# A change to a kernel

A Trainium2 kernel in raw Bass. Each change is traced through the code before it is run; then its result is given, and at the end why.

## The inputs

From the reference program:

~~~python
D_MODEL = 1024
BATCH = 1
SEQ = 512
DEPTH = 2
DEC_BATCH = 8
DEC_SEQ = 8
PAST_LEN = 4096
PAGE_SIZE = 128
D_MIX = D_MODEL
D_CONV = D_MIX // 4
CONV_WIDTH = 31
N_GDN_HEADS = 4
GDN_HEAD_DIM = D_MIX // (2 * N_GDN_HEADS)
D_GDN = N_GDN_HEADS * GDN_HEAD_DIM
GDN_CONV = 4
GDN_CHUNK = 64
D_LRU = D_MIX - D_CONV - D_GDN
N_LRU_BLOCKS = 4
LRU_BLOCK = D_LRU // N_LRU_BLOCKS
LRU_CONV = 4
LRU_C = 8.0
D_FF = 2816
N_EXPERTS = 8
TOP_K = 2
D_FF_EXPERT = 1408
MOE_BLOCK = 128
N_DENSE_LAYERS = (DEPTH + 1) // 2
N_MOE_LAYERS = DEPTH // 2
EPS = 1e-6
IN_SIZES = (D_CONV, D_CONV, 3 * D_GDN, D_GDN, N_GDN_HEADS, N_GDN_HEADS, D_LRU, D_LRU)
D_IN = sum(IN_SIZES)
kernel_name = 'hybrid_conv_gdn_rglru_adaln_step'
~~~

The reference program's inputs, by name, type and shape:

~~~text
x_prompt: float32 [1, 512, 1024]
x_sample: float32 [8, 8, 1024]
c_prompt: float32 [1, 1024]
c_sample: float32 [8, 1024]
state_conv_a: float32 [2, 8, 30, 256]
state_conv_qkv: float32 [2, 8, 3, 1536]
state_delta: float32 [2, 8, 4, 128, 128]
state_conv_lru: float32 [2, 8, 3, 256]
state_lru: float32 [2, 8, 256]
w_ada: float32 [2, 1024, 6144]
b_ada: float32 [2, 6144]
norm1: float32 [2, 1024]
norm2: float32 [2, 1024]
w_in: float32 [2, 1024, 3080]
w_out: float32 [2, 1024, 1024]
conv_a_w: float32 [2, 31, 256]
conv_a_b: float32 [2, 256]
ln_a_g: float32 [2, 256]
ln_a_b: float32 [2, 256]
conv_qkv_w: float32 [2, 4, 1536]
gdn_a_log: float32 [2, 4]
gdn_dt_bias: float32 [2, 4]
gdn_norm: float32 [2, 128]
conv_lru_w: float32 [2, 4, 256]
conv_lru_b: float32 [2, 256]
lru_w_a: float32 [2, 4, 64, 64]
lru_b_a: float32 [2, 256]
lru_w_i: float32 [2, 4, 64, 64]
lru_b_i: float32 [2, 256]
lru_lambda: float32 [2, 256]
lru_norm: float32 [2, 256]
ffn_wg: float32 [1, 1024, 2816]
ffn_wu: float32 [1, 1024, 2816]
ffn_wd: float32 [1, 2816, 1024]
router_w: float32 [1, 1024, 8]
router_b: float32 [1, 8]
moe_wg: float32 [1, 8, 1024, 1408]
moe_wu: float32 [1, 8, 1024, 1408]
moe_wd: float32 [1, 8, 1408, 1024]
final_norm: float32 [1024]
~~~

## The kernel

This version passes the check below. Parts that the changes do not touch are left out, as marked.

~~~python
from contextlib import ExitStack
import concourse.bass as bass
from concourse import mybir
F32 = mybir.dt.float32
U32 = mybir.dt.uint32
F32R = mybir.dt.float32r
ALU = mybir.AluOpType
ACT = mybir.ActivationFunctionType
AX_X = mybir.AxisListType.X
P = 128
L = 2
TP = 512
NB = 8
NS = 8
TS = NB * NS
T = TP + TS
HN = T // 2
HP = TP - HN
G9 = NB + 1
D = 1024
KD = D // P
M_ADA = 6 * KD
M_IN = 24
FF = 22
NE = 8
FE = 11
H = 4
WA = 31
WQ = 4
EPS = 1e-6
RING = 4
SLOT = FE * P
WK = KD * P
# ... lines 34 to 38 left out
CAP = 256
ROUNDS = 3
NPASS = ROUNDS * NE
CW = WQ - 1 + TP + NB * (WQ - 1 + NS)
SO = WQ - 1 + TP
CA = WA - 1 + TP + NB * (WA - 1 + NS)
AO = WA - 1 + TP
A_VAL, A_GATE, LRU_X, LRU_G, QKV, ZT = 0, 2, 4, 6, 8, 20
LEVELS = 7
SLEVELS = 3
NCH = 5
C_ID, C_TRI, C_BTRI, C_BONE, C_BM, C_IOTA, C_LVL = 0, 128, 256, 320, 384, 392, 400
C_SLOT = C_LVL + LEVELS * P
# ... lines 52 to 54 left out
for _name, _w in (("b_ada", M_ADA), ("norm1", KD), ("norm2", KD), ("conv_a_w", 2 * WA), ("conv_qkv_w", 12 * WQ),
                  ("conv_lru_w", 2 * WQ), ("conv_a_b", 2), ("ln_a_g", 2), ("ln_a_b", 2), ("conv_lru_b", 2),
                  ("lru_b_a", 2), ("lru_b_i", 2), ("lru_lambda", 2), ("lru_norm", 2), ("gdn_norm", 1),
                  ("a_log", H), ("dt_bias", H)):
# ... lines 59 to 74 stand in the diff
        _f += _nf
        _t += _nt
LOG1P = [1.0 / (2 * i + 1) for i in range(9, 0, -1)]
def build(nc, io):
    ctx = ExitStack()
    with ctx:
        sb = lambda name, shape, dt=F32: ctx.enter_context(nc.sbuf_tensor(name, shape, dt))
        sem = lambda name: ctx.enter_context(nc.semaphore(name))
        xT = sb("xT", [P, KD, T])
        hT = sb("hT", [P, KD, T])
        ring_f = sb("ring", [P, RING3 * SLOT])
        RS = sb("RS", [P, T])
        EPSC = sb("EPSC", [P, 2])
        SQ = sb("SQ", [P, 2, T])
        CO = sb("CO", [P, C_END])
        ONES = sb("ONES", [P, P])
        PA = sb("PA", [P, L, PCOLS])
        CT = sb("CT", [P, KD, G9])
# ... lines 93 to 102 left out
        SM = sb("SM", [P, 16, NCH * H])
# ... lines 104 to 116 left out
        PG = sb("PG", [P, NCH, 2, NPASS + 1])
        GS = sb("GS", [P, 2])
        with ExitStack() as mixers:
            mb_ = lambda name, shape: mixers.enter_context(nc.sbuf_tensor(name, shape, F32))
            PJ = mb_("PJ", [P, M_IN * CW])
            UA = mb_("UA", [P, 2, CA])
            QC = mb_("QC", [P, 12, T])
            XA = mb_("XA", [P, 2, T])
# ... lines 125 to 131 left out
            MROW = mb_("MROW", [G9, 2, P])
# ... lines 133 to 142 left out
        SG_ = sb("SG_", [P, NCH, CAP], F32R)
        SGT = sb("SGT", [P, 2, T], F32R)
        UH, UL = sb("UH", [P, RING3, WK], F32R), sb("UL", [P, RING3, WK], F32R)
# ... lines 146 to 151 stand in the diff
        raw3 = lambda s, w: ring_f[:, s * SLOT:s * SLOT + w]
        hf = hT[:].rearrange("p k t -> p (k t)")
        AF = hf[:, 0:2 * T].rearrange("p (b t) -> p b t", b=2)
        BR = hf[:, 2 * T:4 * T].rearrange("p (a t) -> p a t", a=2)
        JUNK = hf[:, 4 * T:5 * T]
# ... lines 157 to 161 left out
        w4 = lambda i: wk(i).rearrange("p (h c) -> p h c", h=H)
        lw = lambda i: PJ[:, work0 + i * 2 * T:work0 + (i + 1) * 2 * T].rearrange("p (c t) -> p c t", c=2)
        ident, tri = CO[:, C_ID:C_ID + P], CO[:, C_TRI:C_TRI + P]
# ... lines 165 to 167 left out
        par = lambda name, l, i=0, w=1: PA[:, l, PC[name][0] + i:PC[name][0] + i + w]
        pv_s = lambda ap: ap.rearrange("p (b s) -> p b s", s=NS)
# ... lines 170 to 176 stand in the diff
            pg_ready pool_own q_silu qg_ready r_ready rhs_ready rows_out rs_sqrt s_ready sc_pe silu_z
            sm_mask sm_pe sm_upd small_exp small_exp2 small_ready small_tanh sp_exp sp_zero sq_ready
# ... lines 179 to 181 left out
        S = {n: sem(n) for n in names}
# ... lines 183 to 185 left out
        free_m, free_s = [S["free_m0"], S["free_m1"]], [S["free_s0"], S["free_s1"]]
        block = ctx.enter_context(nc.Block())
        def slot_of(f0, s):
            return (f0 + s) % RING
        def wait_landed(eng, f0, s, j):
            eng.wait_ge(landed[(f0 + s) % RING], (j + ((f0 + s) // RING + 1)) * 16)
        @block.sync
        def _(sp):
# ... lines 194 to 196 left out
            def stream(src, f0, nf, rnd, guard=True):
                with sp.Fori(0, nf // rnd) as j:
                    for s in range(rnd):
                        if guard:
                            sp.wait_ge(S["w_used"], j * rnd + (f0 + s - RING + 1))
                        sp.dma_start(ring[:, slot_of(f0, s), :], src(j, s)).then_inc(landed[slot_of(f0, s)], 16)
            for l in range(L):
# ... lines 204 to 221 stand in the diff
                            g = hv * G3 + i
                            src, w = (io["ffn_gu"][hv * 2 * FE + i], WK) if i < 2 * FE else (io["ffn_dn"][hv, i - 2 * FE], SLOT)
                            fill3(src, w, g, g - 2 if g > 2 else None)
                    for i in range(AHEAD):
                        fill3(io["ffn_gu"][i], WK, 2 * G3 + i, 2 * G3 + i - 2)
                    sp.wait_ge(S["wl_ready"], B_MOE)
                else:
                    sp.wait_ge(S["nr_ready"], 1)
                    rounds = sp.value_load(NR[0:1, 0:1], min_val=1, max_val=ROUNDS)
                    with sp.Fori(0, rounds) as rd:
                        with sp.Fori(0, NE) as e:
                            for i in range(GX):
                                src = io["moe_gu"][e, i] if i < 2 * FE else io["moe_dn"][e, i - 2 * FE]
# ... lines 235 to 241 left out
        def chunk(n):
            return (slice(n * P, n * P + P), P, LEVELS) if n < 4 else (slice(TP, T), TS, SLEVELS)
        BANK_P, BANK_T = (6, 4), (7, 0)
        pair = lambda ap: ap.rearrange("p (a h c) -> p a h c", a=2, h=2)
        tg = lambda g: pair(wk(9 + g))
# ... lines 247 to 265 stand in the diff
                        pe.wait_ge(S["conv_a"], 2 * l + c + 1)
                        src = XA[:, c, :]
# ... lines 268 to 276 stand in the diff
            mm(PB[7][0:TS, 80:84], btri, g[0:TS, 16:20], start=True, stop=True)
            mm(PB[7][:, 84:100], ONES[:], g[:, 0:16], start=True, stop=True)
            mm(PB[7][0:TS, 100:104], bone, g[0:TS, 16:20], start=True, stop=True)
# ... lines 280 to 302 stand in the diff
                q = NCH * l + n
                b4 = lambda i, rows=P, w=P: PB[i][0:rows, 0:H * w].rearrange("p (h c) -> p h c", h=H)
                kT = lambda hh: QC[:, H + hh, tok]
                qT = lambda hh: QC[:, hh, tok]
                pe.wait_ge(S["q_silu"], 12 * (l + 1))
# ... lines 308 to 385 left out
                else:
                    for b in range(NB):
# ... lines 388 to 390 left out
                        for hh in range(H):
                            end = mm(b4(6 + b % 2)[:, hh, :], w4(7 + b % 2)[0:TS, hh, :], w4(13)[0:TS, hh, :], start=True, stop=True)
# ... lines 393 to 400 stand in the diff
            pe.matmul(out, a[0], b[1], start=False, stop=False)
            return pe.matmul(out, a[1], b[0], start=False, stop=last)
        def ffn_pe(pe, l):
            t0 = TILE["ffn", l]
# ... lines 405 to 424 left out
        def router_pe(pe, l):
            mm = pe.matmul
            for n in range(NCH):
                tok = slice(n * P, min((n + 1) * P, T))
# ... lines 429 to 433 left out
            for n in range(NCH):
                tok = slice(n * P, min((n + 1) * P, T))
# ... lines 436 to 532 left out
        def _(pe):
# ... lines 534 to 541 left out
            def tile_mms(slot, b, nk, rhs, first=True, last=True, k0=0):
                for k in range(nk):
                    w = ring[:, slot, k * P:(k + 1) * P]
                    a, z = first and k == 0, last and k == nk - 1
                    mm(PM[b][:, 0:HN], w, rhs(k0 + k)[:, 0:HN], start=a, stop=z)
                    end = mm(PS[b][:, 0:HN], w, rhs(k0 + k)[:, HN:T], start=a, stop=z)
                end.then_inc(S["w_used"], 1)
# ... lines 549 to 557 stand in the diff
                            wait_landed(pe, f0, per * s + i, j * per)
                            ada_mms(pe, slot_of(f0, per * s + i), (na * s + i) % 2)
                        wait_landed(pe, f0, per * s + na, j * per)
                        if not (peeled and t0 + s < 2):
                            wait_free(s % 2, j * 2 + (t0 + s) // 2)
# ... lines 563 to 572 stand in the diff
                norm_sums(2 * l)
                if l == 0:
                    pe.wait_ge(S["c_act"], 1)
                    pe.wait_ge(S["rs_sqrt"], 2)
                    for i in range(ADA_FIRST):
                        wait_landed(pe, 0, i, 0)
                        ada_mms(pe, i % RING, i % 2)
                        if i > 0:
                            ada_turn(pe, (i - 1) % 2, i, slice((i - 1) * G9, i * G9))
# ... lines 582 to 595 stand in the diff
                gemm(l, "out", KD, h)
# ... lines 597 to 601 left out
                else:
# ... lines 603 to 613 stand in the diff
            fn(SM[:, 12, 0:H], par("a_log", l, 0, H), ACT.Exp).then_inc(S["small_tanh"], 1)
# ... lines 615 to 623 stand in the diff
                for a in range(2):
                    act.wait_ge(S["lru_g_pe"], 4 * l + 2 * c + a + 1)
# ... lines 626 to 631 stand in the diff
            act.wait_ge(S["small_ready"], 4 * l + 3)
            fn(SM[:, 6, :], SM[:, 4, :], ACT.Exp).then_inc(S["small_exp2"], 1)
            fn(SM[:, 8, :], SM[:, 7, :], ACT.Exp).then_inc(S["small_exp2"], 1)
            fn(SM[:, 9, :], SM[:, 5, :], ACT.Exp).then_inc(S["small_exp2"], 1)
            fn(ELS[:], ELS[:], ACT.Exp).then_inc(S["small_exp2"], 1)
            for c in range(2):
# ... lines 638 to 650 stand in the diff
            act.wait_ge(S["yc_pe"], l + 1)
# ... lines 652 to 673 stand in the diff
                for hh in range(H):
                    e = fn(w4(1)[0:m, hh, :], b4(1, m)[:, hh, :], ACT.Copy, scale=SM[0:m, 2, n * H + hh:n * H + hh + 1])
                e.then_inc(S["tr_evac"], 1)
                act.wait_ge(S["mat_pe"], q + 1)
                fn(w4(3)[:, :, 0:m], b4(4, P, m), ACT.Exp).then_inc(S["eg_ready"], 1)
# ... lines 679 to 686 left out
                if n == 4:
                    act.wait_ge(S["ks_pe"], q + 1)
                    fn(w4(11)[:, :, 0:m], b4(1, P, m), ACT.Copy).then_inc(S["ks_copied"], 1)
                act.wait_ge(S["vn_pe"], q + 1)
                fn(w4(13)[0:m], b4(2, m), ACT.Copy).then_inc(S["vn_copied"], 1)
                act.wait_ge(S["o_pe"], q + 1)
# ... lines 693 to 721 stand in the diff
            if last_use is not None:
                act.wait_ge(S["w3_used"], last_use)
            act.activation(high, raw, ACT.Copy).then_inc(S["wh_ready"], 1)
        def ffn_act(act, l):
            fn, t0, q = act.activation, TILE["ffn", l], 2 * l + 1
# ... lines 727 to 802 left out
        def _(act):
            fn = act.activation
            def squares(q):
# ... lines 806 to 812 left out
                for k in range(KD):
                    if KD * q + k >= 2:
                        act.wait_ge(S["sq_used"], KD * q + k - 1)
                    fn(SQ[:, k % 2, :], xT[:, k, :], ACT.Square).then_inc(S["sq_ready"], 1)
            def root(q):
# ... lines 818 to 826 stand in the diff
                for k in range(KD):
                    act.wait_ge(S["h_mul"], KD * q + k + 1)
                    fn(hT[:, k, 0:TP], hT[:, k, 0:TP], ACT.Identity, scale=AM[:, q, k, 0:1], bias=MOD[:, l, 3 * KD * w + k, 0:1]).then_inc(S["h_main"], 1)
# ... lines 830 to 834 left out
            for l in range(L):
                squares(2 * l)
                root(2 * l)
                if l == 0:
                    for i in range(ADA_FIRST):
                        row_out(i % 2, i + 1)
# ... lines 841 to 848 stand in the diff
                    act.wait_ge(S["w_used"], f0 + per * (s + 1))
                    func = ACT.Copy if s < 2 else ACT.Tanh
                    smp = pj[:, s, SO:CW].rearrange("p (b c) -> p b c", c=WQ - 1 + NS)[:, :, WQ - 1:]
# ... lines 852 to 870 stand in the diff
                if l % 2 == 0:
# ... lines 872 to 876 left out
        def mixer_dve(dve, l, then, log1p_steps, modulation):
            t0 = TILE["in", l]
# ... lines 879 to 886 left out
            def conv(dst, src, so, width, w, bias, last_sem):
                step = width - 1 + NS
                for k in range(width):
                    smp = src[:, so:].rearrange("p (b c) -> p b c", c=step)[:, :, k:k + NS]
# ... lines 891 to 909 left out
            for c in range(2):
                dve.wait_ge(free_s[c], t0 // 2 + 3)
                o = PC["conv_lru_w"][0] + c * WQ
                conv(XL[:, c, :], pj[:, LRU_X + c, :], SO, WQ, PA[:, l, o:o + WQ], par("conv_lru_b", l, c), S["conv_l"])
            for i in range(12):
                dve.wait_ge(free_s[i % 2], (t0 + QKV + i) // 2 + 1)
# ... lines 916 to 922 stand in the diff
            sm = lambda i: SM[:, i, :]
            v3 = lambda i: SM[:, i, :].rearrange("p (n h) -> p n h", h=H)
            b3 = lambda ap: ap.unsqueeze(1).broadcast_to([P, NCH, H])
            then(dve.tensor_tensor(v3(10), ABt[:, :, H:2 * H], b3(par("dt_bias", l, 0, H)), ALU.add))
            dve.scalar_tensor_tensor(sm(0), sm(10), -1.0, sm(10), ALU.mult, ALU.min).then_inc(S["ab_gates"], 1)
# ... lines 928 to 933 left out
            dve.tensor_scalar(sm(2), sm(11), 0.5, 0.5, ALU.mult, ALU.add).then_inc(S["small_ready"], 1)
            dve.tensor_tensor(GSEL[:], SM[0:TS, 3, 16:20].unsqueeze(1).broadcast_to([TS, NB, H]),
# ... lines 936 to 943 stand in the diff
                ins = dve.tensor_tensor(XA[:, c, :], XA[:, c, :], RS[:], ALU.mult)
                ins.then_inc(S["ln_done"], 1)
# ... lines 946 to 979 left out
            for c in range(2):
                then(dve.tensor_tensor(hs[:, c, 0:TP], hs[:, c, 0:TP], pj[:, LRU_G + c, SO - TP:SO], ALU.mult))
                gs = pj[:, LRU_G + c, SO:CW].rearrange("p (b c) -> p b c", c=WQ - 1 + NS)[:, :, WQ - 1:]
                dve.tensor_tensor(pv_s(hs[:, c, TP:T]), pv_s(hs[:, c, TP:T]), gs, ALU.mult).then_inc(S["lru_scan"], 1)
            dve.wait_ge(S["lru_scan"], 2 * (l + 1))
            dve.wait_ge(S["yc_sqrt"], l + 1)
            then(dve.reciprocal(RS[:], RS[:]))
# ... lines 987 to 998 stand in the diff
                b4 = lambda i, rows=P, w=P: PB[i][0:rows, 0:H * w].rearrange("p (h c) -> p h c", h=H)
                col = lambda i, hh, rows=m: SM[0:rows, i, n * H + hh:n * H + hh + 1]
# ... lines 1001 to 1007 stand in the diff
                mb = lambda ap: ap.unsqueeze(1).broadcast_to([m, H, m])
                dve.wait_ge(S["eg_ready"], q + 1)
                dd, uu, qd = w4(4)[0:m, :, 0:m], w4(5)[0:m, :, 0:m], w4(6)[0:m, :, 0:m]
# ... lines 1011 to 1017 stand in the diff
                mb2 = lambda ap: ap.unsqueeze(1).broadcast_to([m, 2, m])
                def um_level(v):
                    dve.tensor_tensor(w4(7 + v % 2)[0:m, :, 0:m], uu, mb(lvl(v, m)), ALU.mult).then_inc(S["um_ready"], 1)
# ... lines 1021 to 1039 left out
                src = b4(1, m)
                if n < 4:
                    dve.wait_ge(S["ks_pe"], q + 1)
                else:
                    dve.wait_ge(S["ks_tr"], l + 1)
                    src = b4(5, m)
                for hh in range(H):
                    ins = dve.scalar_tensor_tensor(w4(12)[0:m, hh, :], src[:, hh, :], col(15, hh), w4(1)[0:m, hh, :], ALU.mult, ALU.add)
# ... lines 1048 to 1074 left out
        def ffn_dve(dve, l, residual_at):
            t0, q = TILE["ffn", l], 2 * l + 1
            for k in range(KD):
                dve.wait_ge(S["hh_ready"], k + 1)
                dve.tensor_tensor(HL[:, k, :], hT[:, k, :], f32(HH[:, k, :]), ALU.subtract).then_inc(S["hl_ready"], 1)
# ... lines 1080 to 1240 left out
        def _(dve):
            own = [0]
            def then(ins):
                own[0] += 1
                ins.then_inc(S["dve_own"], 1)
                dve.wait_ge(S["dve_own"], own[0])
# ... lines 1247 to 1256 left out
            def modulation(b):
                dve.wait_ge(S["mod_pe"], ADA_BATCH[b + 1])
                for l in range(L):
                    lo, hi = max(ADA_BATCH[b], l * M_ADA), min(ADA_BATCH[b + 1], (l + 1) * M_ADA)
                    if lo < hi:
                        w = hi - lo
                        tiles = PB[4][:, (lo - ADA_BATCH[b]) * G9:(hi - ADA_BATCH[b]) * G9].rearrange("p (m g) -> p m g", g=G9)
                        lo -= l * M_ADA
                        then(dve.tensor_tensor(MOD[:, l, lo:lo + w], tiles, par("b_ada", l, lo, w).unsqueeze(2).broadcast_to([P, w, G9]), ALU.add))
                for q in [q for q in range(2 * L) if MOD_BATCH[q] == b + 1]:
                    l, w = q // 2, q % 2
                    then(dve.scalar_tensor_tensor(AM[:, q], MOD[:, l, KD * (3 * w + 1):KD * (3 * w + 2), :], 1.0,
                                                  par(f"norm{w + 1}", l, 0, KD).unsqueeze(2).broadcast_to([P, KD, G9]), ALU.add, ALU.mult))
                dve.sem_inc(S["mod_done"], 1)
# ... lines 1271 to 1287 left out
            def residual_at(l, b, m, g0):
# ... lines 1289 to 1293 left out
                dve.tensor_tensor(pv_s(tmp), pv_s(PS[b][:, HP:HN]), gm[:, 1:G9].unsqueeze(2).broadcast_to([P, NB, NS]), ALU.mult).then_inc(free_s[b], 1)
                return xm, tmp
            dve.memset(ONES[:], 1.0).then_inc(S["ones_ready"], 1)
# ... lines 1297 to 1303 stand in the diff
            lam = PA[:, :, o:o + 2]
# ... lines 1305 to 1311 left out
                then(dve.tensor_scalar(LM[:, :, 6 + a, :], PA[:, :, o:o + 2], 0.5, None, ALU.mult))
# ... lines 1313 to 1329 stand in the diff
                else:
# ... lines 1331 to 1334 left out
        def _(pool):
            own = [0]
            def then(ins):
                own[0] += 1
                ins.then_inc(S["pool_own"], 1)
                pool.wait_ge(S["pool_own"], own[0])
            for l in range(L):
# ... lines 1342 to 1378 left out
                for n in range(NCH):
                    tok, m, _ = chunk(n)
# ... lines 1381 to 1425 left out
def _layout(np, a):
    x = np.concatenate([a["x_prompt"][0], a["x_sample"].reshape(TS, D)], 0)
    feat = lambda v: np.moveaxis(v.reshape(*v.shape[:-1], -1, P), -1, 0)
    w_in = a["w_in"]
# ... lines 1430 to 1451 left out
        "w_ada": _tiles(np, a["w_ada"]).reshape(L * M_ADA, P, KD * P), "w_in": _tiles(np, w24).reshape(L, M_IN, P, KD * P),
        "w_out": _tiles(np, a["w_out"]).reshape(L, KD, P, KD * P),
# ... lines 1454 to 1462 left out
_OUT = {"y": (P, KD, T), "n_a": (L, P, 2, NB, WA - 1), "n_ap": (L, P, 2, WA - 1), "n_q": (L, P, 14, G9, WQ - 1),
        "n_l": (L, P, 2 * G9), "n_dp": (L, P, H, P), "n_d": (L, P, NB, H, P)}
def kernel(**inputs):
# ... lines 1466 to 1470 left out
    io = {k: nc.dram_tensor("in_" + k, v.shape, F32, kind="ExternalInput").ap() for k, v in arrays.items()}
    io.update({k: nc.dram_tensor("out_" + k, s, F32, kind="ExternalOutput").ap() for k, s in _OUT.items()})
# ... lines 1473 to 1485 left out
~~~

## The check

Each version is built for the chip and then run in the instruction-level simulator with its race detector on. The run must end, and the outputs must be finite and agree with the reference within bounds. A version can fail by a data race, a semaphore race, a deadlock, NaN or inf, wrong values, a read of memory that it has not written, or a refusal by the build. The simulator fills memory that was never written with NaN and refuses most reads of bytes that still belong to an earlier tile.

## Change 1, to the kernel above

~~~diff
--- before.py
+++ after.py
@@ -59,16 +59,19 @@
     PC[_name] = (_n, _w)
     _n += _w
 PCOLS = _n
-ADA_FIRST = 2 * KD
-ADA_IN, ADA_OUT = (2, 1), (0, 1)
-ADA_BATCH = (0, ADA_FIRST, ADA_FIRST + ADA_IN[0] * M_IN, L * M_ADA - ADA_OUT[1] * KD, L * M_ADA)
-PER = {(s, l): 1 + n for s, v in (("in", ADA_IN), ("out", ADA_OUT)) for l, n in enumerate(v)}
-ADA0 = {("in", 0): ADA_BATCH[1], ("in", 1): ADA_BATCH[2], ("out", 1): ADA_BATCH[3]}
+M_Z = H
+M_CONV = M_IN - M_Z
+ADA_WITH, ADA_MID = (2, 1), (KD * 2, 0)
+ADA_FIRST = L * M_ADA - sum(ADA_WITH) * M_CONV - sum(ADA_MID)
+ADA_BATCH = (0, ADA_FIRST, ADA_FIRST + ADA_WITH[0] * M_CONV, L * M_ADA - ADA_WITH[1] * M_CONV, L * M_ADA)
+ADA0 = (ADA_BATCH[1], ADA_BATCH[3])
+IN_BATCH = (1, 3)
+MOD_BATCH = {0: 1, 1: 2, 2: 3, 3: 4}
 FILL, TILE = {}, {}
 _f = _t = 0
 for _l in range(L):
     _stages = [("ada", ADA_FIRST, 0)] if _l == 0 else []
-    _stages += [("in", PER["in", _l] * M_IN, M_IN), ("out", PER["out", _l] * KD, KD)]
+    _stages += [("in", (1 + ADA_WITH[_l]) * M_CONV, M_CONV), ("z", M_Z, M_Z), ("mid", ADA_MID[_l], 0), ("out", KD, KD)]
     _stages += [("ffn", 0, 2 * G3)] if _l % 2 == 0 else []
     for _s, _nf, _nt in _stages:
         FILL[_s, _l], TILE[_s, _l] = _f, _t
@@ -146,6 +149,7 @@
         scratch = nc.dram_tensor("gate_rows", (2 * (NPASS + 1), T), F32, kind="Internal").ap()
         PB = [ctx.enter_context(nc.psum_tensor(f"PB{i}", [P, 512], F32)) for i in range(8)]
         ROW = [PB[7 - b][0:G9, 0:P] for b in range(2)]
+        MID_ROW = [PB[2 * b][0:G9, 0:P] for b in range(2)]
         PM, PS = [PB[0], PB[2]], [PB[1], PB[3]]
         pj = PJ[:, :].rearrange("p (m c) -> p m c", c=CW)
         ring = ring_f[:, 0:RING * WK].rearrange("p (s c) -> p s c", s=RING)
@@ -170,7 +174,7 @@
         names = """row_out mod_pe ab_gates ab_pe act_own af_ready ah_ready al_ready bf_ready bh_ready bl_ready br_landed c_act
             cnt_pe consts conv_a conv_l conv_q dd_exp dd_min dd_ready dve_own eg_ready free_m0 free_m1
             free_s0 free_s1 gat_pe gate_exp gc_pe gelu_ready glu_ready gt_copied gt_pe h_main h_mul h_small
-            hh_ready hl_ready ht_pe hth_ready htl_ready in_small ks_copied ks_pe ks_tr l2_done l2_pe l2_sq
+            hh_ready hl_ready ht_pe hth_ready htl_ready in_small ks_copied ks_pe ks_tr rk_ready l2_pe l2_sq
             l2_sqrt lam_abs lg_exp lg_pe ln_done ln_mean ln_sq ln_sub ln_sum ln_used lru_g_pe lru_new
             lru_scan lru_sqrt lru_t lru_tz mat_pe mk_ready mod_done moe_done new_states nr_ready o_copied
             o_pe on_pe on_scaled on_sq on_sqrt ones_ready out_done out_states p_copied p_pe pads_ready
@@ -204,18 +208,21 @@
                 if l == 0:
                     stream(lambda j, s: io["w_ada"][s], 0, RING, RING, guard=False)
                     stream(lambda j, s: io["w_ada"][j * RING + (RING + s)], RING, ADA_FIRST - RING, RING)
-                for stage, nt in (("in", M_IN), ("out", KD)):
-                    per = PER[stage, l]
-                    def source(j, s):
-                        if s % per == per - 1:
-                            return io["w_" + stage][l, j * 4 + s // per]
-                        return io["w_ada"][j * (4 * (per - 1)) + (ADA0[stage, l] + s // per * (per - 1) + s % per)]
-                    stream(source, FILL[stage, l], per * nt, 4 * per)
+                na = ADA_WITH[l]
+                def source(j, s):
+                    if s % (na + 1) == na:
+                        return io["w_in"][l, j * 4 + s // (na + 1)]
+                    return io["w_ada"][j * (4 * na) + (ADA0[l] + s // (na + 1) * na + s % (na + 1))]
+                stream(source, FILL["in", l], (na + 1) * M_CONV, 4 * (na + 1))
+                stream(lambda j, s: io["w_in"][l, M_CONV + s], FILL["z", l], M_Z, M_Z)
+                if ADA_MID[l]:
+                    stream(lambda j, s: io["w_ada"][j * 4 + (ADA_BATCH[2] + s)], FILL["mid", l], ADA_MID[l], 4)
+                stream(lambda j, s: io["w_out"][l, j * 4 + s], FILL["out", l], KD, 4)
                 def fill3(src, w, s, used):
                     if used is not None:
                         sp.wait_ge(S["wl_ready"], used)
                     sp.dma_start(raw3(s % RING3, w), src).then_inc(landed3[s % RING3], 16)
-                sp.wait_ge(S["w_used"], FILL["out", l] + PER["out", l] * KD)
+                sp.wait_ge(S["w_used"], FILL["out", l] + KD)
                 if l % 2 == 0:
                     for hv in range(2):
                         for i in range(G3):
@@ -247,19 +254,15 @@
         inv_t = lambda hh: tg(hh // 2)[:, 0, hh % 2, :]
         inv_tt = lambda hh: tg(hh // 2)[:, 1, hh % 2, :]
         LVL_ALL = [(n, v) for n in range(NCH) for v in range(chunk(n)[2])]
-        def ada_mms(pe, slot, b):
+        def ada_mms(pe, slot, b, row=None):
             for k in range(KD):
-                end = pe.matmul(ROW[b], CT[:, k, :], ring[:, slot, k * P:(k + 1) * P], start=(k == 0), stop=(k == KD - 1))
+                end = pe.matmul((row or ROW)[b], CT[:, k, :], ring[:, slot, k * P:(k + 1) * P], start=(k == 0), stop=(k == KD - 1))
             end.then_inc(S["w_used"], 1)
         def ada_turn(pe, b, done, col):
             pe.wait_ge(S["row_out"], done)
             pe.matmul(PB[4][:, col], MROW[:, b, :], ident[0:G9, 0:G9], start=True, stop=True).then_inc(S["mod_pe"], 1)
-        def mixer_pe(pe, l):
+        def mixer_pe(pe, l, z_tile):
             mm = pe.matmul
-            t1 = TILE["in", l] + M_IN
-            for b in range(2):
-                pe.wait_ge(free_m[b], t1 // 2)
-                pe.wait_ge(free_s[b], t1 // 2)
             for r in range(2):
                 for c in range(2):
                     if r == 0:
@@ -268,9 +271,10 @@
                     else:
                         pe.wait_ge(S["ln_sq"], 2 * l + c + 1)
                         src = SQ[:, c, :]
-                    mm(PB[2 * r][:, 0:HN], ONES[:], src[:, 0:HN], start=(c == 0), stop=(c == 1))
-                    end = mm(PB[2 * r + 1][:, 0:HN], ONES[:], src[:, HN:T], start=(c == 0), stop=(c == 1))
+                    mm(PB[5][:, 0:HN], ONES[:], src[:, 0:HN], start=(c == 0), stop=(c == 1))
+                    end = mm(PB[6][:, 0:HN], ONES[:], src[:, HN:T], start=(c == 0), stop=(c == 1))
                 end.then_inc(S["ln_sum"], 1)
+                z_tile(r)
             pe.wait_ge(S["small_ready"], 4 * l + 2)
             g = SM[:, 3, :]
             mm(PB[7][:, 64:80], tri, g[:, 0:16], start=True, stop=True)
@@ -280,23 +284,44 @@
             mm(PB[7][:, 104:136], ONES[0:TS, :], GSEL[:].rearrange("p b h -> p (b h)"), start=True, stop=True).then_inc(S["gc_pe"], 1)
             pe.wait_ge(S["conv_l"], 2 * (l + 1))
             pe.wait_ge(S["in_small"], 16 * 8 * (l + 1))
+            pe.wait_ge(S["ln_mean"], 2 * (l + 1))
             for c in range(2):
                 for a in range(2):
                     if 2 * c + a > 0:
                         pe.wait_ge(S["lru_t"], 4 * l + 2 * c + a)
                     mm(PB[5][:, 0:HN], WL[:, a, c, :], XL[:, c, 0:HN], start=True, stop=True)
                     mm(PB[6][:, 0:HN], WL[:, a, c, :], XL[:, c, HN:T], start=True, stop=True).then_inc(S["lru_g_pe"], 1)
+                    if c == 0:
+                        z_tile(2 + a)
+            t1 = TILE["z", l] + M_Z
+            for b in range(2):
+                pe.wait_ge(free_m[b], t1 // 2)
+                pe.wait_ge(free_s[b], t1 // 2)
+            def ada_mid(lo, hi):
+                pe.wait_ge(S["mod_done"], IN_BATCH[l] + 1)
+                for i in range(lo, hi):
+                    wait_landed(pe, FILL["mid", l], i, 0)
+                    ada_mms(pe, slot_of(FILL["mid", l], i), i % 2, MID_ROW)
+                    if i > lo:
+                        ada_turn(pe, (i - 1) % 2, ADA_BATCH[2] + i, slice((i - 1) * G9, i * G9))
+                ada_turn(pe, i % 2, ADA_BATCH[2] + i + 1, slice(i * G9, (i + 1) * G9))
+            half = ADA_MID[l] // 2
+            if half:
+                ada_mid(0, half)
+            for hh in range(H):
+                pe.wait_ge(S["l2_sq"], H * l + hh + 1)
+                for n in range(NCH):
+                    tok, m, _ = chunk(n)
+                    end = mm(PB[1][0:m, n * H + hh:n * H + hh + 1], SQ[:, hh % 2, tok], ONES[:, 0:1], start=True, stop=True)
+                end.then_inc(S["l2_pe"], 1)
+            if half:
+                ada_mid(half, 2 * half)
             for c in range(2):
                 pe.wait_ge(S["yc_sq"], 2 * l + c + 1)
                 mm(PB[5][:, 0:HN], ONES[:], SQ[:, c, 0:HN], start=(c == 0), stop=(c == 1))
                 end = mm(PB[6][:, 0:HN], ONES[:], SQ[:, c, HN:T], start=(c == 0), stop=(c == 1))
             end.then_inc(S["yc_pe"], 1)
-            for i in range(2 * H):
-                pe.wait_ge(S["l2_sq"], 8 * l + i + 1)
-                mm(PM[i % 2][:, 0:HN], ONES[:], SQ[:, i % 2, 0:HN], start=True, stop=True)
-                mm(PS[i % 2][:, 0:HN], ONES[:], SQ[:, i % 2, HN:T], start=True, stop=True).then_inc(S["l2_pe"], 1)
-            pe.wait_ge(S["mod_done"], l + 2)
-            pe.wait_ge(S["l2_done"], 8 * (l + 1))
+            pe.wait_ge(S["l2_sqrt"], 2 * (l + 1))
             pe.wait_ge(S["yc_sqrt"], l + 1)
             for n in range(NCH):
                 tok, m, levels = chunk(n)
@@ -393,8 +418,10 @@
                         end.then_inc(S["sm_pe"], 1)
             for hh in range(H):
                 pe.wait_ge(S["on_sq"], H * l + hh + 1)
-                mm(PM[hh % 2][:, 0:HN], ONES[:], SQ[:, hh % 2, 0:HN], start=True, stop=True)
-                mm(PS[hh % 2][:, 0:HN], ONES[:], SQ[:, hh % 2, HN:T], start=True, stop=True).then_inc(S["on_pe"], 1)
+                for i in range(2):
+                    mm(PM[hh % 2][:, 0:HN], ONES[:], SQ[:, i, 0:HN], start=(i == 0), stop=(i == 1))
+                    end = mm(PS[hh % 2][:, 0:HN], ONES[:], SQ[:, i, HN:T], start=(i == 0), stop=(i == 1))
+                end.then_inc(S["on_pe"], 1)
             pe.wait_ge(S["on_sqrt"], 2 * H * (l + 1))
         def three(pe, out, a, b, first, last):
             pe.matmul(out, a[0], b[0], start=first, stop=False)
@@ -549,9 +576,10 @@
             def wait_free(b, count):
                 pe.wait_ge(free_m[b], count)
                 pe.wait_ge(free_s[b], count)
-            def gemm(l, stage, nf, rhs):
-                f0, t0, per = FILL[stage, l], TILE[stage, l], PER[stage, l]
-                na = per - 1
+            def gemm(l, stage, nt, rhs):
+                f0, t0 = FILL[stage, l], TILE[stage, l]
+                na = ADA_WITH[l] if stage == "in" else 0
+                per = 1 + na
                 def rnd(j, peeled):
                     for s in range(4):
                         for i in range(na):
@@ -563,10 +591,10 @@
                         tile_mms(slot_of(f0, per * s + na), s % 2, KD, rhs)
                         for i in range(na):
                             n = na * s + i
-                            ada_turn(pe, n % 2, j * (4 * na) + (ADA0[stage, l] + n + 1), bass.ds(j * (4 * na * G9) + n * G9, G9))
+                            ada_turn(pe, n % 2, j * (4 * na) + (ADA0[l] + n + 1), bass.ds(j * (4 * na * G9) + n * G9, G9))
                 if t0 == 0:
                     rnd(0, True)
-                with pe.Fori(1 if t0 == 0 else 0, nf // RING) as j:
+                with pe.Fori(1 if t0 == 0 else 0, nt // 4) as j:
                     rnd(j, False)
             h = lambda k: hT[:, k, :]
             for l in range(L):
@@ -582,14 +610,18 @@
                     ada_turn(pe, i % 2, i + 1, slice(i * G9, (i + 1) * G9))
                 pe.wait_ge(S["h_main"], KD * (2 * l + 1))
                 pe.wait_ge(S["h_small"], 2 * l + 1)
-                gemm(l, "in", M_IN, h)
+                gemm(l, "in", M_CONV, h)
                 for n in range(NCH):
                     tok = slice(n * P, min((n + 1) * P, T))
                     m = tok.stop - tok.start
                     for k in range(KD):
                         end = mm(PB[7][0:m, n * 8:n * 8 + 8], hT[:, k, tok], WAB[:, l, k, :], start=(k == 0), stop=(k == KD - 1))
                 end.then_inc(S["ab_pe"], 1)
-                mixer_pe(pe, l)
+                def z_tile(i):
+                    wait_landed(pe, FILL["z", l], i, 0)
+                    wait_free(i % 2, (TILE["z", l] + i) // 2)
+                    tile_mms(slot_of(FILL["z", l], i), i % 2, KD, h)
+                mixer_pe(pe, l, z_tile)
                 pe.wait_ge(S["ya_ready"], 2 * (l + 1))
                 pe.wait_ge(S["yb_ready"], H * (l + 1))
                 pe.wait_ge(S["yc_ready"], 2 * (l + 1))
@@ -603,11 +635,13 @@
                     router_pe(pe, l)
                     moe_pe(pe, l)
             norm_sums(2 * L)
-        def mixer_act(act, l):
+        def mixer_act(act, l, z_out, row_out):
             fn = act.activation
-            t1 = TILE["in", l] + M_IN
             for fr in free_m + free_s:
-                act.wait_ge(fr, t1 // 2)
+                act.wait_ge(fr, TILE["z", l] // 2)
+            for i in range(12):
+                act.wait_ge(S["conv_q"], 12 * l + i + 1)
+                fn(QC[:, i, :], QC[:, i, :], ACT.Silu).then_inc(S["q_silu"], 1)
             act.wait_ge(S["ab_gates"], l + 1)
             fn(SM[:, 1, :], SM[:, 0, :], ACT.Exp).then_inc(S["small_exp"], 1)
             fn(SM[:, 11, :].rearrange("p (n h) -> p n h", h=H), ABt[:, :, 0:H], ACT.Tanh, scale=0.5).then_inc(S["small_tanh"], 1)
@@ -615,9 +649,11 @@
             for c in range(2):
                 act.wait_ge(S["ln_sub"], 2 * l + c + 1)
                 fn(SQ[:, c, :], XA[:, c, :], ACT.Square).then_inc(S["ln_sq"], 1)
+            z_out(0)
             act.wait_ge(S["ln_sum"], 2 * l + 2)
-            fn(RS[:, 0:HN], PB[2][:, 0:HN], ACT.Sqrt, scale=1.0 / 256, bias=EPSC[:, 0:1]).then_inc(S["ln_mean"], 1)
-            fn(RS[:, HN:T], PB[3][:, 0:HN], ACT.Sqrt, scale=1.0 / 256, bias=EPSC[:, 0:1]).then_inc(S["ln_mean"], 1)
+            fn(RS[:, 0:HN], PB[5][:, 0:HN], ACT.Sqrt, scale=1.0 / 256, bias=EPSC[:, 0:1]).then_inc(S["ln_mean"], 1)
+            fn(RS[:, HN:T], PB[6][:, 0:HN], ACT.Sqrt, scale=1.0 / 256, bias=EPSC[:, 0:1]).then_inc(S["ln_mean"], 1)
+            z_out(1)
             act.wait_ge(S["conv_q"], 12 * (l + 1))
             act.wait_ge(S["new_states"], l + 1)
             for c in range(2):
@@ -626,6 +662,8 @@
                     bias = LM[:, l, 6 + a, c:c + 1]
                     fn(lw(a)[:, c, 0:HN], PB[5][:, 0:HN], ACT.Tanh, scale=0.5, bias=bias).then_inc(S["act_own"], 1)
                     fn(lw(a)[:, c, HN:T], PB[6][:, 0:HN], ACT.Tanh, scale=0.5, bias=bias).then_inc(S["lru_t"], 1)
+                    if c == 0:
+                        z_out(2 + a)
             act.wait_ge(S["lru_t"], 4 * (l + 1))
             for c in range(2):
                 fn(lw(2)[:, c, :], lw(0)[:, c, :], ACT.Tanh, scale=LM[:, l, 5, c:c + 1], bias=LM[:, l, 5, c:c + 1]).then_inc(S["lru_tz"], 1)
@@ -638,13 +676,24 @@
                 fn(pj[:, LRU_G + c, SO - TP:CW], pj[:, LRU_G + c, SO - TP:CW], ACT.Gelu_apprx_tanh).then_inc(S["gelu_ready"], 1)
             act.wait_ge(S["lru_tz"], 2 * (l + 1))
             fn(lw(4)[:], lw(2)[:], ACT.Sqrt).then_inc(S["lru_sqrt"], 1)
+            for i in range(ADA_MID[l] // 2):
+                row_out(i % 2, FILL["mid", l] + i + 1, MID_ROW)
             for c in range(2):
                 act.wait_ge(S["ln_done"], 2 * l + c + 1)
                 fn(hT[:, c, :], XA[:, c, :], ACT.Silu, scale=par("ln_a_g", l, c), bias=par("ln_a_b", l, c)).then_inc(S["ya_ready"], 1)
-            for i in range(12):
-                act.wait_ge(S["conv_q"], 12 * l + i + 1)
-                fn(QC[:, i, :], QC[:, i, :], ACT.Silu).then_inc(S["q_silu"], 1)
+            for hh in range(H):
+                act.wait_ge(S["q_silu"], 12 * l + H + hh + 1)
+                if hh >= 2:
+                    act.wait_ge(S["l2_pe"], H * l + hh - 1)
+                fn(SQ[:, hh % 2, :], QC[:, H + hh, :], ACT.Square).then_inc(S["l2_sq"], 1)
+            for fr in free_m + free_s:
+                act.wait_ge(fr, (TILE["z", l] + M_Z) // 2)
             fn(pj[:, ZT:ZT + H, SO - TP:CW], pj[:, ZT:ZT + H, SO - TP:CW], ACT.Silu).then_inc(S["silu_z"], 1)
+            act.wait_ge(S["l2_pe"], H * (l + 1))
+            fn(SM[:, 13, 0:16], PB[1][:, 0:16], ACT.Sqrt, bias=EPSC[:, 0:1]).then_inc(S["l2_sqrt"], 1)
+            fn(SM[0:TS, 13, 16:20], PB[1][0:TS, 16:20], ACT.Sqrt, bias=EPSC[0:TS, 0:1]).then_inc(S["l2_sqrt"], 1)
+            for i in range(ADA_MID[l] // 2, ADA_MID[l]):
+                row_out(i % 2, FILL["mid", l] + i + 1, MID_ROW)
             for c in range(2):
                 act.wait_ge(S["lru_scan"], 2 * l + c + 1)
                 fn(SQ[:, c, :], lw(3)[:, c, :], ACT.Square).then_inc(S["yc_sq"], 1)
@@ -652,22 +701,12 @@
             act.wait_ge(S["ln_used"], l + 1)
             fn(RS[:, 0:HN], PB[5][:, 0:HN], ACT.Sqrt, scale=1.0 / 256, bias=EPSC[:, 0:1]).then_inc(S["act_own"], 1)
             fn(RS[:, HN:T], PB[6][:, 0:HN], ACT.Sqrt, scale=1.0 / 256, bias=EPSC[:, 0:1]).then_inc(S["yc_sqrt"], 1)
-            for i in range(2 * H):
-                act.wait_ge(S["q_silu"], 12 * (l + 1))
-                if i >= 2:
-                    act.wait_ge(S["l2_pe"], 8 * l + i - 1)
-                else:
-                    act.wait_ge(S["yc_pe"], l + 1)
-                fn(SQ[:, i % 2, :], QC[:, i, :], ACT.Square).then_inc(S["l2_sq"], 1)
-                if i > 0:
-                    l2_root(act, l, i - 1)
-            l2_root(act, l, 2 * H - 1)
             for n in range(NCH):
                 tok, m, levels = chunk(n)
                 q = NCH * l + n
                 act.wait_ge(S["tr_pe"], q + 1)
                 b4 = lambda i, rows=P, w=P: PB[i][0:rows, 0:H * w].rearrange("p (h c) -> p h c", h=H)
-                act.wait_ge(S["small_exp2"], 4 * (l + 1))
+                act.wait_ge(S["rk_ready"], l + 1)
                 for hh in range(H):
                     e = fn(w4(0)[0:m, hh, :], b4(0, m)[:, hh, :], ACT.Copy, scale=SM[0:m, 8, n * H + hh:n * H + hh + 1])
                 e.then_inc(S["tr_evac"], 1)
@@ -693,29 +732,21 @@
                 fn(hT[:, 2:2 + H, tok], b4(3, P, m), ACT.Copy).then_inc(S["o_copied"], 1)
             for hh in range(H):
                 act.wait_ge(S["o_copied"], NCH * (l + 1))
-                if hh >= 2:
-                    act.wait_ge(S["on_pe"], H * l + hh - 1)
-                fn(SQ[:, hh % 2, :], hT[:, 2 + hh, :], ACT.Square).then_inc(S["on_sq"], 1)
+                if hh > 0:
+                    act.wait_ge(S["on_pe"], H * l + hh)
+                fn(SQ[:, 0, :], QC[:, hh, :], ACT.Square, scale=P * EPS ** 0.5)
+                fn(SQ[:, 1, :], hT[:, 2 + hh, :], ACT.Square).then_inc(S["on_sq"], 1)
                 if hh > 0:
                     on_root(act, l, hh - 1)
             on_root(act, l, H - 1)
-        def l2_root(act, l, i):
-            s = float(P) if i < H else 1.0
-            act.wait_ge(S["l2_pe"], 8 * l + i + 1)
-            if i > 0:
-                act.wait_ge(S["l2_done"], 8 * l + i)
-            else:
-                act.wait_ge(S["yc_ready"], 2 * (l + 1))
-            bias = EPSC[:, 1:2] if i < H else EPSC[:, 0:1]
-            act.activation(RS[:, 0:HN], PM[i % 2][:, 0:HN], ACT.Sqrt, scale=s, bias=bias).then_inc(S["l2_sqrt"], 1)
-            act.activation(RS[:, HN:T], PS[i % 2][:, 0:HN], ACT.Sqrt, scale=s, bias=bias).then_inc(S["l2_sqrt"], 1)
         def on_root(act, l, hh):
             act.wait_ge(S["on_pe"], H * l + hh + 1)
             if hh > 0:
                 act.wait_ge(S["on_scaled"], H * l + hh)
-            act.activation(RS[:, 0:HN], PM[hh % 2][:, 0:HN], ACT.Sqrt, scale=1.0 / P, bias=EPSC[:, 0:1]).then_inc(S["on_sqrt"], 1)
-            act.activation(RS[:, HN:T], PS[hh % 2][:, 0:HN], ACT.Sqrt, scale=1.0 / P, bias=EPSC[:, 0:1]).then_inc(S["on_sqrt"], 1)
-        MOD_BATCH = {0: 1, 1: 2, 2: 2, 3: 3}
+            else:
+                act.wait_ge(S["yc_ready"], 2 * (l + 1))
+            act.activation(RS[:, 0:HN], PM[hh % 2][:, 0:HN], ACT.Sqrt, scale=1.0 / P, bias=EPSC[:, 1:2]).then_inc(S["on_sqrt"], 1)
+            act.activation(RS[:, HN:T], PS[hh % 2][:, 0:HN], ACT.Sqrt, scale=1.0 / P, bias=EPSC[:, 1:2]).then_inc(S["on_sqrt"], 1)
         X_DONE = {1: 2 * KD, 2: 6 * KD, 3: 8 * KD}
         def split_high(act, raw, high, s, g, last_use):
             act.wait_ge(landed3[s], g[1])
@@ -818,9 +849,14 @@
                 act.wait_ge(S["sq_used"], KD * (q + 1))
                 fn(RS[:, 0:HN], PB[5][:, 0:HN], ACT.Sqrt, scale=1.0 / D, bias=EPSC[:, 0:1]).then_inc(S["rs_sqrt"], 1)
                 fn(RS[:, HN:T], PB[6][:, 0:HN], ACT.Sqrt, scale=1.0 / D, bias=EPSC[:, 0:1]).then_inc(S["rs_sqrt"], 1)
-            def row_out(b, used):
+            def row_out(b, used, row=None):
                 act.wait_ge(S["w_used"], used)
-                fn(MROW[:, b, :], ROW[b], ACT.Copy).then_inc(S["row_out"], 1)
+                fn(MROW[:, b, :], (row or ROW)[b], ACT.Copy).then_inc(S["row_out"], 1)
+            def tile_out(row, b):
+                fn(row[:, WQ - 1:WQ - 1 + HN], PM[b][:, 0:HN], ACT.Copy).then_inc(free_m[b], 1)
+                fn(row[:, WQ - 1 + HN:SO], PS[b][:, 0:HP], ACT.Copy)
+                smp = row[:, SO:CW].rearrange("p (b c) -> p b c", c=WQ - 1 + NS)[:, :, WQ - 1:]
+                fn(smp, pv_s(PS[b][:, HP:HN]), ACT.Copy).then_inc(free_s[b], 1)
             def modulate(q):
                 l, w = q // 2, q % 2
                 act.wait_ge(S["mod_done"], MOD_BATCH[q])
@@ -841,8 +877,8 @@
                 modulate(2 * l)
                 f0 = FILL["in", l]
                 act.wait_ge(S["pads_ready"], l + 1)
-                per = PER["in", l]
-                na = per - 1
+                na = ADA_WITH[l]
+                per = na + 1
                 for s in range(4):
                     for i in range(na):
                         row_out((na * s + i) % 2, f0 + per * s + i + 1)
@@ -852,19 +888,16 @@
                     fn(pj[:, s, WQ - 1:WQ - 1 + HN], PM[s % 2][:, 0:HN], func, scale=0.5).then_inc(free_m[s % 2], 1)
                     fn(pj[:, s, WQ - 1 + HN:SO], PS[s % 2][:, 0:HP], func, scale=0.5)
                     fn(smp, pv_s(PS[s % 2][:, HP:HN]), func, scale=0.5).then_inc(free_s[s % 2], 1)
-                with act.Fori(1, M_IN // RING) as j:
+                with act.Fori(1, M_CONV // RING) as j:
                     for s in range(RING):
                         for i in range(na):
                             row_out((na * s + i) % 2, j * (4 * per) + (f0 + per * s + i + 1))
                         act.wait_ge(S["w_used"], j * (4 * per) + (f0 + per * (s + 1)))
-                        row = PJ[:, bass.ds((j * RING + s) * CW, CW)]
-                        fn(row[:, WQ - 1:WQ - 1 + HN], PM[s % 2][:, 0:HN], ACT.Copy).then_inc(free_m[s % 2], 1)
-                        fn(row[:, WQ - 1 + HN:SO], PS[s % 2][:, 0:HP], ACT.Copy)
-                        smp = row[:, SO:CW].rearrange("p (b c) -> p b c", c=WQ - 1 + NS)[:, :, WQ - 1:]
-                        fn(smp, pv_s(PS[s % 2][:, HP:HN]), ACT.Copy).then_inc(free_s[s % 2], 1)
-                mixer_act(act, l)
-                for i in range(ADA_OUT[l] * KD):
-                    row_out(i % 2, FILL["out", l] + 2 * i + 1)
+                        tile_out(PJ[:, bass.ds((j * RING + s) * CW, CW)], s % 2)
+                def z_out(i):
+                    act.wait_ge(S["w_used"], FILL["z", l] + i + 1)
+                    tile_out(PJ[:, (ZT + i) * CW:(ZT + i + 1) * CW], i % 2)
+                mixer_act(act, l, z_out, row_out)
                 squares(2 * l + 1)
                 root(2 * l + 1)
                 modulate(2 * l + 1)
@@ -916,7 +949,7 @@
                 o = PC["conv_qkv_w"][0] + i * WQ
                 conv(QC[:, i, :], pj[:, QKV + i, :], SO, WQ, PA[:, l, o:o + WQ], None, S["conv_q"])
             dve.wait_ge(S["conv_q"], 12 * (l + 1))
-            modulation(l + 1)
+            modulation(IN_BATCH[l])
             dve.wait_ge(S["ab_pe"], l + 1)
             then(dve.tensor_copy(ABt[:, 0:4, :], PB[7][:, 0:32].rearrange("p (n c) -> p n c", c=8)))
             then(dve.tensor_copy(ABt[0:TS, 4, :], PB[7][0:TS, 32:40]))
@@ -936,8 +969,8 @@
                               bm.unsqueeze(2).broadcast_to([TS, NB, H]), ALU.mult).then_inc(S["small_ready"], 1)
             dve.wait_ge(S["ln_sum"], 2 * l + 1)
             for c in range(2):
-                then(dve.scalar_tensor_tensor(XA[:, c, 0:HN], PB[0][:, 0:HN], -1.0 / 256, XA[:, c, 0:HN], ALU.mult, ALU.add))
-                dve.scalar_tensor_tensor(XA[:, c, HN:T], PB[1][:, 0:HN], -1.0 / 256, XA[:, c, HN:T], ALU.mult, ALU.add).then_inc(S["ln_sub"], 1)
+                then(dve.scalar_tensor_tensor(XA[:, c, 0:HN], PB[5][:, 0:HN], -1.0 / 256, XA[:, c, 0:HN], ALU.mult, ALU.add))
+                dve.scalar_tensor_tensor(XA[:, c, HN:T], PB[6][:, 0:HN], -1.0 / 256, XA[:, c, HN:T], ALU.mult, ALU.add).then_inc(S["ln_sub"], 1)
             dve.wait_ge(S["ln_mean"], 2 * (l + 1))
             then(dve.reciprocal(RS[:], RS[:]))
             for c in range(2):
@@ -987,12 +1020,16 @@
             for c in range(2):
                 dve.scalar_tensor_tensor(hT[:, 6 + c, :], hs[:, c, :], par("lru_norm", l, c), RS[:], ALU.mult, ALU.mult).then_inc(S["yc_ready"], 1)
             dve.wait_ge(S["yc_ready"], 2 * (l + 1))
-            for i in range(2 * H):
-                dve.wait_ge(S["l2_sqrt"], 16 * l + 2 * (i + 1))
-                then(dve.reciprocal(RS[:], RS[:]))
-                dve.tensor_tensor(QC[:, i, :], QC[:, i, :], RS[:], ALU.mult).then_inc(S["l2_done"], 1)
-            dve.wait_ge(S["l2_done"], 8 * (l + 1))
+            dve.wait_ge(S["l2_sqrt"], 2 * (l + 1))
+            dve.wait_ge(S["small_exp2"], 4 * (l + 1))
+            then(dve.reciprocal(sm(13), sm(13)))
+            then(dve.tensor_tensor(sm(8), sm(8), sm(13), ALU.mult))
+            then(dve.tensor_tensor(sm(14), sm(2), sm(13), ALU.mult))
+            dve.tensor_tensor(sm(15), sm(15), sm(13), ALU.mult).then_inc(S["rk_ready"], 1)
+            dve.wait_ge(S["rk_ready"], l + 1)
             dve.memset(SP_[:], 0.0).then_inc(S["sp_zero"], 1)
+            if ADA_MID[l]:
+                modulation(2)
             for n in range(NCH):
                 tok, m, levels = chunk(n)
                 q = NCH * l + n
@@ -1001,7 +1038,7 @@
                 mask = tri if n < 4 else btri
                 for hh in range(H):
                     then(dve.tensor_scalar(w4(7)[0:m, hh, 0:m], mask[0:m, :], col(3, hh), None, ALU.mult))
-                    ins = dve.tensor_scalar(w4(8)[0:m, hh, 0:m], ident[0:m, 0:m], col(2, hh), None, ALU.mult)
+                    ins = dve.tensor_scalar(w4(8)[0:m, hh, 0:m], ident[0:m, 0:m], col(14, hh), None, ALU.mult)
                     if hh < H - 1:
                         then(ins)
                 ins.then_inc(S["rhs_ready"], 1)
@@ -1011,7 +1048,8 @@
                 then(dve.tensor_tensor(dd, b4(4, m, m), SM[0:m, 4, n * H:(n + 1) * H].unsqueeze(2).broadcast_to([m, H, m]), ALU.subtract))
                 dve.tensor_scalar(dd, dd, 0.0, None, ALU.min).then_inc(S["dd_min"], 1)
                 dve.wait_ge(S["dd_exp"], q + 1)
-                then(dve.tensor_tensor(dd, dd, mb(mask[0:m, :]), ALU.mult))
+                for hh in range(H):
+                    then(dve.scalar_tensor_tensor(dd[:, hh], dd[:, hh], col(13, hh), mask[0:m, :], ALU.mult, ALU.mult))
                 then(dve.tensor_tensor(uu, b4(2, m, m), dd, ALU.mult))
                 then(dve.tensor_tensor(uu, uu, b4(5, m, m), ALU.mult))
                 dve.tensor_tensor(qd, b4(3, m, m), dd, ALU.mult).then_inc(S["dd_ready"], 1)
@@ -1297,7 +1335,7 @@
             dve.memset(SM[:], 0.0).then_inc(S["ones_ready"], 1)
             then(dve.memset(ABt[:], 0.0))
             then(dve.memset(EPSC[:, 0:1], EPS))
-            then(dve.memset(EPSC[:, 1:2], EPS * P))
+            then(dve.memset(EPSC[:, 1:2], EPS * EPS * P))
             then(dve.memset(LG[:], 0.0))
             dve.wait_ge(S["consts"], 8 * 16)
             o = PC["lru_lambda"][0]
@@ -1313,17 +1351,15 @@
             for l in range(L):
                 norm_apply(2 * l)
                 mixer_dve(dve, l, then, log1p_steps, modulation)
-                f0, per = FILL["out", l], PER["out", l]
+                f0 = FILL["out", l]
                 with dve.Fori(0, 2) as j:
                     for s in range(4):
                         m = j * 4 + s
-                        dve.wait_ge(S["w_used"], j * (4 * per) + (f0 + per * (s + 1)))
+                        dve.wait_ge(S["w_used"], j * 4 + (f0 + s + 1))
                         xm, tmp = residual_at(l, s % 2, m, 2 * KD)
                         dve.wait_ge(free_m[s % 2], j * 2 + (TILE["out", l] + s) // 2 + 1)
                         dve.wait_ge(free_s[s % 2], j * 2 + (TILE["out", l] + s) // 2 + 1)
                         dve.tensor_tensor(xm[:, TP:T], xm[:, TP:T], tmp, ALU.add).then_inc(S["x_ready"], 2)
-                if ADA_OUT[l]:
-                    modulation(l + 2)
                 norm_apply(2 * l + 1)
                 if l % 2 == 0:
                     ffn_dve(dve, l, residual_at)
~~~

### Trace

1. The hunks in order.
- Constants: M_Z=4, M_CONV=20, ADA_WITH=(2,1), ADA_MID=(16,0), and new FILL/TILE stages "z" and "mid".
- MID_ROW: rows in PB[0] and PB[2]. Semaphore l2_done is replaced by rk_ready.
- sync: streams for in, z, mid and out, and the `w_used` limit.
- `ada_mms` gains `row`. `mixer_pe` gains `z_tile` and loses its opening free_m/free_s waits. LN sums move from PB[0..3] to PB[5], PB[6].
- PE: z tiles among the LN and LRU matmuls; `ada_mid`; key norms in columns of PB[1]; the `mod_done` and `l2_done` waits before the chunks go.
- PE output norm: accumulates two SQ halves in PM/PS.
- ACT: silu first, z_out, LN roots from PB[5]/PB[6], l2 into SM 13, new output-norm squares and bias, `tile_out`.
- DVE: LN subtraction from PB[5]/PB[6], rk products in SM 8, 14, 15, dd scaled by col(13), `modulation(2)`, EPSC[1].
- Out loop of DVE: plain fill indices.

2. Constants. ADA_FIRST = 96-60-16 = 20; ADA_BATCH = (0,20,60,76,96). FILL: ada 0, in 20, z 80, mid 84, out 100; layer 1: in 108, z 148, out 152. For l=0, "in" streams 60 fills in 5 trips of 12, three per slot, and `wait_landed` adds `j * per` = 3j: equal. z: one trip of 4. mid: 4 trips of 4. w_used after layer 0 is 20+60+4+16+8 = 108 = FILL["out",0]+KD. Layer 1: 40 fills in 5 trips of 8. All counts agree.

3. Does each modulate find its columns? q=0 needs tiles 0..15, batch 0 ends at 20. q=1 needs 24..39, batch 1 ends at 60. q=2 needs 48..63, batch 2 ends at 76. q=3 needs 72..87, batch 3 ends at 96. The widest batch is 40*9 = 360 columns of PB[4]. This holds.

4. z tiles. For l=0, `wait_free(i % 2, (TILE["z", l] + i) // 2)` asks for 10, 10, 11, 11; 20 "in" tiles give 10 per bank and z_out(0), z_out(1) the eleventh. z_out(0) comes before ACT's `ln_sum` wait and PE issues z_tile(0) before r=1, so there is no cycle. PE reads hT for z; ACT writes `hT[:, c, :]` only after z_out(3) has waited for w_used of the last tile.

5. LN sums, which now reuse banks. In the first version r=0 wrote PB[0], PB[1] and r=1 wrote PB[2], PB[3]. Now both passes run `mm(PB[5][:, 0:HN], ONES[:], src[:, 0:HN], start=(c == 0), ...)` and the same into PB[6].
At l=0: r=0 ends with ln_sum = 1. DVE then runs c=0: it reads PB[5], then PB[6], and increments ln_sub to 1. It goes on to c=1 and reads PB[5] and PB[6] again, since the same sum is subtracted from XA[:, 1]; ln_sub becomes 2 only after that.
ACT, on ln_sub 1, squares XA[:, 0] into SQ[:, 0] and raises ln_sq to 1.
PE at r=1, c=0 waits only `pe.wait_ge(S["ln_sq"], 2 * l + c + 1)` = 1, then writes PB[5] with start=True, and PB[6].

6. Does anything order DVE's c=1 reads before that write? The chain into the PE write is DVE c=0, ln_sub 1, ACT Square c=0, ln_sq 1. DVE c=1 lies after the first link on DVE and is in no link. z_tile(0) stands between the passes on PE, but its waits are `landed` and free counts 10, which DVE's subtraction does not feed; it can also finish long before DVE reaches `ln_sum`, as DVE has its modulation and gate work first. The ln_sq 2 wait comes at c=1, after the write of c=0. No line closes it. The write can replace the mean by a partial sum of squares, and the PSUM page says that a TensorE write and a VectorE read of one bank and quadrant at once raise a collision. Layer 1 has the same gap with ln_sq 3.

7. After that: LN roots to LRU. ACT's roots read PB[5]/PB[6] and raise ln_mean; PE waits `pe.wait_ge(S["ln_mean"], 2 * (l + 1))` before the LRU matmuls write there. Closed. ROW[1] in PB[6] was copied before the last ada_turn, which waits row_out.

8. ada_mid. mms(i) writes bank i%2; turn(i-1) waits row_out 60+i, so a row is read before i+1 overwrites it. MROW[i%2] is rewritten after w_used of mms(i), issued after turn(i-2); MATMULs complete in program order, as the TensorE page states. PE has waited for free 12 on PB[0..3] before it starts. PB[4] is guarded by mod_done 2. Halves of 8 end with turns 68 and 76, and ACT copies 8 at each of its two places.

9. Key norms: `mm(PB[1][0:m, ...], SQ[:, hh % 2, tok], ONES[:, 0:1], start=True, stop=True)` is K=128, N=1, and no group accumulates, so cleared bits do no harm. ACT reads columns 16:20 on 64 rows only, as written. SQ is reused after l2_pe; PE waits `l2_sqrt` before the chunks overwrite PB[1].

10. Removed mod_done wait: for l=1 modulation(3) finishes before DVE raises small_ready, which PE waits for; that closes it. For l=0 modulation(2) precedes DVE's chunk 0 rhs_ready; the PE lines that write PB[4] are left out.

11. Algebra. The key factor enters as rk on rows (dd by col(13)), on columns (col(14) = beta*rk), in col(15) and SM 8. The unscaled q gives an output-norm root of mean(o²) + P·eps·ssq + P·eps²; `scale=P * EPS ** 0.5`, 1/P and `EPS * EPS * P` produce exactly that. SQ reuse waits on_pe, and RS waits yc_ready.

12. `dve.reciprocal(sm(13), sm(13))` spans rows 64..127 of columns 16:20, which l2_sqrt does not write. SM was set to zero at the start; whether left-out lines put something else in SM 13 is not visible. If not, 1/0 gives inf in rows that the printed chunk 4 code does not read. A possible second fault, met later.

13. Weighing. The LN race in steps 5 and 6 lies wholly in printed lines, occurs in layer 0, and precedes the reciprocal of step 12. The forecast is a race on PB[5]/PB[6] between PE's second LN pass and DVE's subtraction for c=1.

Verdict before the run: it fails with a data race (chance of passing: 6 in 100).

### Result

The version failed with a data race.

~~~text
PsumBankConflict: PSUM bank conflict (core 0): PE WRITE(PB5) and the earlier DVE READ(PB5) both use PSUM bank 5, partitions 0-31, and nothing orders them: the earlier instruction is DVE instruction #309 and engine PE is only synchronized with DVE instructions through #308.
Prior Instruction I-10055 : DVE TensorScalarPtr out=[dt.float32@XA_set+576:[[1152, 128], [1, 288]]] in=[dt.float32@PB5_set:[[512, 128], [1, 288]], -0.00390625, dt.float32@XA_set+576:[[1152, 128], [1, 288]]] op0=AluOpType.mult reverse0=False op1=AluOpType.add reverse1=False apply_transpose=False is_tensor_scalar_addr=False is_scalar_tensor_tensor=True is_tensor_tensor_scan=False negate_second_output=False  update:S[dve_own]++1
Current Instruction I-1690 :  PE Matmult wait:S[ln_sq]>=1 out=[dt.float32@PB5_set:[[512, 128], [1, 288]]] in=[dt.float32@SQ_set:[[1152, 128], [1, 288]], dt.float32@ONES_set:[[128, 128], [1, 128]]] start_tensor_calc=True stop_tensor_calc=False tile_size=(128, 128) tile_position=(0, 0) 
~~~

## Trying a fix

Steps 5 and 6 found this. DVE #309 reads PB[5] into `XA_set+576`: with T=576 and HN=288 that is `XA[:, 1, 0:HN]`, c=1. PE's write from `SQ_set` waits only `ln_sq` 1, covering #308. The second pass must wait for both subtractions, `ln_sub` 2*(l+1).

~~~diff
--- before.py
+++ after.py
@@ -270,4 +270,5 @@
                         src = XA[:, c, :]
                     else:
+                        pe.wait_ge(S["ln_sub"], 2 * (l + 1))
                         pe.wait_ge(S["ln_sq"], 2 * l + c + 1)
                         src = SQ[:, c, :]
~~~

`ln_sub` reaches 2*(l+1) only on DVE's c=1 read of PB[6], after `then` has closed its PB[5] read, so both banks are free in both layers. DVE reaches it on `ln_sum` from the first pass alone, so no cycle forms. The remaining risk is a fault this race hid: infinities from `dve.reciprocal(sm(13), sm(13))` in rows 64 to 127, or an ordering with left-out lines. Passing is likelier than not. Chance of passing: 72 in 100.

The patched version passed the check.

The run confirms that the added wait closes the race and that no other fault hid behind it in the simulator; the patched version was not run on a chip. The patch cures the fault. It gives up the overlap of the second pass's c=0 matmuls with DVE's c=1 subtraction, which the shared banks rule out anyway where both use the same bank. Asking for `ln_sq` 2 * (l + 1) before c=0 would also serve, through ACT's second Square. The wait's repeat at c=1 adds nothing.

## Why change 1 failed

The deciding rule is in the message and on the Trainium skill's PSUM page: two engines in one bank and quadrant must be kept apart. Before the change `PB[2 * r]` gave the second pass PB[2] and PB[3], so it could overtake DVE's reads of the mean harmlessly. On a chip (not run) an overlap raises a collision and the read mostly returns wrong data; without overlap DVE may subtract a sum of squares.

The trace in hindsight. The forecast before the first run was right, and step 6 decided it: DVE's c=1 reads lie in no link from `ln_sub` through `ln_sq` to the PE write.

The patched version keeps the reciprocal of step 12, so the inf doubt is settled for the simulator: it did not fail there. The reason is likely that left-out lines put something other than zero in those rows of SM 13. Step 10 rested on left-out PE lines that write PB[4], and step 12 on left-out lines about SM 13; the passing run supports both in the simulator only.

To carry over. When a change folds two passes with separate PSUM banks into one pair, check that the second pass's first write waits for every read of the first result, not for a semaphore raised after only the first of several readers.
